# A change to a kernel

A Trainium2 kernel in raw Bass. Each change is traced through the code before it is run; then its result is given, and at the end why.

## The inputs

From the reference program:

~~~python
D_MODEL = 1024
BATCH = 1
SEQ = 256
DEPTH = 2
DEC_BATCH = 8
DEC_SEQ = 4
PAST_LEN = 2048
PAGE_SIZE = 128
N_EVEN = (DEPTH + 1) // 2
N_ODD = DEPTH // 2
CONV_WIDTH = 3
N_HEADS = 16
HEAD_DIM = D_MODEL // N_HEADS
N_KV_HEADS = 4
HEADS_PER_GROUP = N_HEADS // N_KV_HEADS
N_BRANCHES = 3
CMP_BLOCK = 32
SEL_BLOCK = 64
CMP_PER_SEL = SEL_BLOCK // CMP_BLOCK
N_SELECTED = 16
WINDOW = 512
N_BUCKETS = 32
MAX_DISTANCE = 128
D_FF = 2816
N_EXPERTS = 8
TOP_K = 2
D_FF_EXPERT = 1408
PLE_DIM = 256
QB_SEL = 16
QB_WIN = 128
EPS = 1e-6
NSA_Q_COLS = N_HEADS * HEAD_DIM
NSA_KV_COLS = N_BRANCHES * N_KV_HEADS * 2 * HEAD_DIM
NSA_IN = NSA_Q_COLS + NSA_KV_COLS + N_BRANCHES * N_HEADS
FORCED_SCORE = 1e4
NEG = -1e30
kernel_name = "hybrid_conv_nsa_moe_ple_step"
~~~

The reference program's inputs, by name, type and shape:

~~~text
x_prompt: float32 [1, 256, 1024]
x_sample: float32 [8, 4, 1024]
state_conv: float32 [1, 8, 2, 1024]
cache_cmp: float32 [1, 160, 128, 4, 2, 64]
cache_sel: float32 [1, 160, 128, 4, 2, 64]
state_win: float32 [1, 8, 512, 4, 2, 64]
page_table: int32 [8, 16]
p_prompt: float32 [2, 1, 256, 256]
p_sample: float32 [2, 8, 4, 256]
norm_mix: float32 [2, 1024]
norm_ffn: float32 [2, 1024]
norm_ple: float32 [2, 1024]
conv_w_in: float32 [1, 1024, 3072]
conv_w: float32 [1, 3, 1024]
conv_w_out: float32 [1, 1024, 1024]
nsa_w_in: float32 [1, 1024, 2608]
nsa_w_cmp: float32 [1, 32, 4, 2, 64, 64]
nsa_q_norm: float32 [1, 64]
nsa_k_norm: float32 [1, 3, 64]
nsa_w_out: float32 [1, 1024, 1024]
rel_bias: float32 [32, 16]
ffn_w_gate: float32 [1, 1024, 2816]
ffn_w_up: float32 [1, 1024, 2816]
ffn_w_down: float32 [1, 2816, 1024]
moe_router: float32 [1, 1024, 8]
moe_w_gate: float32 [1, 8, 1024, 1408]
moe_w_up: float32 [1, 8, 1024, 1408]
moe_w_down: float32 [1, 8, 1408, 1024]
ple_w_proj: float32 [2, 256, 1024]
ple_w_gate: float32 [2, 1024, 1024]
~~~

## The kernel

This version passes the check below. Parts that the changes do not touch are left out, as marked.

~~~python
import math
from contextlib import ExitStack
import numpy as np
import concourse.bass as bass
from concourse import mybir
D = 1024
T = 288
TP = 256
B = 8
STEPS = 4
C = D // 128
HEADS = 16
GROUPS = 4
R = 4
# ... lines 15 to 17 left out
FE = 1408
FC = FE // 128
EXPERTS = 8
# ... lines 21 to 27 left out
CAP = 96
SPLITS = -(-T // CAP)
MT = 2 * FC
FIXED = EXPERTS - 1
# ... lines 32 to 48 left out
EARLY = [0, 1, 0]
M_SCAT = 2
M_GU = M_SCAT + C
# ... lines 52 to 57 stand in the diff
    for k in range(1, 8):
        o += [(k, L0), (k, L1), (k - 1, T0), (k - 1, T1)]
    o += [(7, T0), (7, T1)]
    return {step: n for n, step in enumerate(o)}
def scatter_turn(c):
    return 4 * (c % 2) + c // 2
def scattered(k):
    return 2 * (k % 4) + k // 4
# ... lines 66 to 101 left out
        last, more = p - 1, p < 3
# ... lines 103 to 147 left out
def trunk(nc, A, O):
# ... lines 149 to 151 left out
    AX = mybir.AxisListType
# ... lines 153 to 157 left out
    with ExitStack() as ctx:
        def sem(name):
            return ctx.enter_context(nc.semaphore(name))
        used = [0]
        def region(name, n):
            t = ctx.enter_context(nc.sbuf_tensor(name, [128, n], f32))
            used[0] += n
            return t
        hT = region("hT", C * T)[:, :].rearrange("p (c t) -> p c t", t=T)
        aT_ = region("aT", C * T)
        aT = aT_[:, :].rearrange("p (c t) -> p c t", t=T)
        gring = region("gring", GS * GT)
        ident = region("ident", 128)
# ... lines 171 to 175 left out
        tri_ = region("tri", 1024)
        tri = tri_[:, :].rearrange("p (i j) -> p i j", j=32)
        vraw = tri_[:, :].rearrange("p (a n) -> p a n", a=2)
        pmask = region("pmask", 16)[:, :].rearrange("p (i n) -> p i n", n=8)
        wgate = region("wgate", C * 48)[:, :].rearrange("p (c n) -> p c n", n=48)
        rout = region("rout", C * 32)[:, :].rearrange("p (c n) -> p c n", n=32)
        esum = region("esum", 8)
        gains = region("gains", 6 * C)
        convw = region("convw", 3 * C)
        state = region("state", C * 16)[:, :].rearrange("p (c b k) -> p c b k", b=B, k=2)
# ... lines 186 to 192 stand in the diff
        tmp = tmp_[:, :].rearrange("p (i t) -> p i t", t=T)
        rs_ = region("rs", 2 * T)
        rs = rs_[:, :].rearrange("p (i t) -> p i t", t=T)
        epsc = region("epsc", 1)
        small = region("small", 416)
        tabC = region("tabC", 256)[:, :].rearrange("p (i n h) -> p i n h", i=2, n=8)
        tS = region("tS", KEYS)
        sample = region("sample", WIN + 4 * 32 + 128 + 2 * B * NB + 4 * 256)
# ... lines 201 to 208 left out
        QN = 11136 + HEADS * 256
        Q = region("Q", QN)
# ... lines 211 to 216 left out
        QB = Q[:, 7296:8832].rearrange("p (r b a m) -> p r b a m", r=3, b=B, a=2)
# ... lines 218 to 230 left out
        X = region("X", 10816)
# ... lines 232 to 246 left out
        S = X[:, 0:KEYS]
# ... lines 248 to 258 left out
        atok = X[:, 0:3072].rearrange("p (i n) -> p i n", i=3)
        at = [3072]
        def taken(n, parts=128):
            at[0] += n
            return X[0:parts, at[0] - n:at[0]]
        ae = taken(C * CAP).rearrange("p (c m) -> p c m", m=CAP)
        pick = taken(3 * CAP).rearrange("p (i m) -> p i m", m=CAP)
        scat = taken(3 * T).rearrange("p (t n) -> p t n", t=3)
        slotn = taken(3 * SPLITS)
# ... lines 268 to 273 stand in the diff
        before = taken(128)
        count = taken(SPLITS * CAP)
        ones1 = taken(128)
        routed = taken(24).rearrange("p (i e) -> p i e", e=8)
        pos1 = taken(24).rearrange("p (i e) -> p i e", e=8)
        NI = EXPERTS * SPLITS
        NX = EXPERTS * (SPLITS - 1)
        xtab = taken(3 * NX + 2 * NI, 1)
        xthr, xe, xs = (xtab[:, NX * i:NX * i + NX] for i in range(3))
        slot1, e0 = (xtab[:, 3 * NX + NI * i:3 * NX + NI * i + NI] for i in range(2))
# ... lines 284 to 289 stand in the diff
        kcp = sg_[:, 256:272].rearrange("p (a n) -> p a n", a=2)
        kcpn = sg_[:, 272:288].rearrange("p (a n) -> p a n", a=2)
        nmps, smps = ([small[:, o:o + 12].rearrange("p (u i r) -> p u i r", u=2, i=2) for o in pair] for pair in ((0, 88), (12, 100)))
        SN = [X[:, KEYS:KEYS + 32], small[:, 48:80]]
# ... lines 294 to 307 left out
        rsm = small[:, 260:263]
        rg = small[:, 264:288].rearrange("p (i e) -> p i e", e=8)
# ... lines 310 to 318 stand in the diff
        psum_full = [sem(f"psum_full{i}") for i in range(PS)]
        psum_drained = [sem(f"psum_drained{i}") for i in range(PS)]
# ... lines 321 to 328 left out
        e_in = [sem(f"e_in{i}") for i in range(FC)]
# ... lines 330 to 333 left out
        moe_full = [sem(f"moe_full{i}") for i in range(MB)]
        moe_drained = [sem(f"moe_drained{i}") for i in range(MB)]
# ... lines 336 to 339 left out
        wcmp_in, lt_in, route_in = sem("wcmp_in"), sem("lt_in"), sem("route_in")
# ... lines 341 to 356 left out
        routed_ready, items_ready, picks_ready, item_cleared = sem("routed_ready"), sem("items_ready"), sem("picks_ready"), sem("item_cleared")
        down_used, silu_ready = sem("down_used"), sem("silu_ready")
        slots_ready, slots_out, slots_in, scat_ready = sem("slots_ready"), sem("slots_out"), sem("slots_in"), sem("scat_ready")
        stored, rows_stored = sem("stored"), sem("rows_stored")
        gathered = [sem(f"gathered{i}") for i in range(2)]
# ... lines 362 to 367 left out
        def full(eng, label, e=0, k=0):
            eng.wait_ge(psum_full[(RES[label] + k) % PS], turn(label, e, k) + 1)
        def drained(eng, label, e=0, k=0):
            eng.wait_ge(psum_drained[(RES[label] + k) % PS], turn(label, e, k) + 1)
        def bank_free(eng, label, e=0, k=0):
            if RES[label] + k >= PS:
                eng.wait_ge(psum_drained[(RES[label] + k) % PS], turn(label, e, k))
        def fill(ins, label, k=0):
            ins.then_inc(psum_full[(RES[label] + k) % PS], 1)
# ... lines 377 to 387 stand in the diff
            return banks[(m_base + q) % PS] if q < PS else pbanks[q - PS]
        def m_full(eng, i, k):
            eng.wait_ge(moe_full[m_place(i, k) % MB], m_turn(i, k) + 1)
        def m_drained(eng, i, k):
            eng.wait_ge(moe_drained[m_place(i, k) % MB], m_turn(i, k) + 1)
        def m_free(eng, i, k):
            q = m_place(i, k) % MB
            if not (isinstance(i, int) and m_turn(i, k) == 0):
                eng.wait_ge(moe_drained[q], m_turn(i, k))
            elif q < PS:
                for label in list(RES)[m_base + 2 - PS:m_base + 2]:
                    if (RES[label] - m_base - q) % PS == 0:
                        drained(eng, label)
            else:
                eng.wait_ge(pbank_drained[q - PS], len(PN))
        def m_fill(ins, i, k):
            ins.then_inc(moe_full[m_place(i, k) % MB], 1)
        def m_drain(ins, i, k):
            ins.then_inc(moe_drained[m_place(i, k) % MB], 1)
# ... lines 407 to 419 left out
        def g_arrived(eng, label, e=0, k=0):
# ... lines 421 to 431 left out
        def g_released(eng, label, e=0):
            kind = label[0]
# ... lines 434 to 459 left out
        def update_of(kind, c):
            return [None, ("co", c), None, ("pp", 0, c), ("wo", c)][kind]
        def h_updated(eng, kind, c, more=0):
            if kind == 0:
                return
            if kind == 2:
                drained(eng, ("db", c // 2))
            elif kind == 5:
                m_drained(eng, (more + 2,), M_SCAT + scatter_turn(c))
            else:
# ... lines 470 to 477 stand in the diff
            o = 4 * DT * (j % 2) + DT * i
            return gring[:, o:o + DT]
        def down_arrived(eng, j, i):
            eng.wait_ge(d_in[4 * (j % 2) + i], 16 * (j // 2 + 1))
        def page(eng, b, i):
            return eng.value_load(ptab[0:1, b * PAGES + i:b * PAGES + i + 1], min_val=0, max_val=POOL - 1)
        def half_pages(eng, b, h, first, arrived):
# ... lines 485 to 487 left out
            for i in range(first, first + 4):
                src = A["cache_cmp"][bass.ds(page(eng, b, PAGES // 2 * h + i), 1), :, :].rearrange("a p n -> (a p) n")
                o = HALF_AT[k] + 512 * i
                eng.dma_start(Q[:, o:o + 512], src).then_inc(arrived[k], 16)
        def four_pages(eng, label, arrived):
            kind, p, t, b2 = label
# ... lines 494 to 500 left out
        def _(sp):
            sp.dma_start(ptab[:, :], A["page_table"]).then_inc(ptab_in, 16)
            for i in range(4):
                sp.dma_start(hT[:, 2 * i:2 * i + 2, :], A["x"][:, 2 * i:2 * i + 2, :]).then_inc(x_in[i], 16)
            g_labels = list(GN)
            def g_load(label, src, more=0):
# ... lines 507 to 509 left out
                sp.dma_start(gslot(label)[:, :], src).then_inc(g_in[n % GS], 16)
# ... lines 511 to 519 left out
            sp.wait_ge(ptab_in, 16)
            early_pages(0)
            late_pages(0)
            for k in range(4):
                sp.dma_start(wc[:, 32 * k:32 * k + 32, :], A["w_cmp"][:, 32 * k:32 * k + 32, :]).then_inc(wcmp_in, 16)
# ... lines 525 to 539 left out
            for j in range(C // 2):
                for i, (e, c) in enumerate(((0, 2 * j), (1, 2 * j), (0, 2 * j + 1), (1, 2 * j + 1))):
# ... lines 542 to 546 left out
                    sp.dma_start(down_tile(j, i), A["dense_down"][e, c]).then_inc(d_in[4 * (j % 2) + i], 16)
# ... lines 548 to 561 left out
            for label in GN:
                if label[0] in ("sk", "sv") and label[3] == 0:
                    four_pages(sp, label, g_in)
                elif label[0] in ("wk", "wv"):
                    kind, p, b2 = label
                    g_load(label, A["win_" + kind[1]][2 * p + b2])
            g_load(("pp", 1, 0), A["ple_proj"][1, 0])
            for c in range(C):
                g_load(("wo", c), A["nsa_out"][c])
# ... lines 571 to 577 stand in the diff
            def gate_up_loads(i, e, first, last):
                for k in range(first, last):
                    n = GN[("m", k)]
                    if k >= GS:
                        g_released(sp, ("m", k - GS), i)
                    elif isinstance(i, int) and i == 0:
                        g_released(sp, g_labels[n - GS])
                    else:
                        g_released(sp, ("m", k - GS + MT), i - 1)
                    sp.dma_start(gslot(("m", k))[:, :], expert_tile(e, k)).then_inc(g_in[n % GS], 16)
            def down_loads(i, e):
                for f in range(FC):
                    if isinstance(i, int) and i == 0:
                        full(sp, ("wo", C - 1) if f == FC - 1 else ("po", 7))
                    elif f < FC - 1:
                        sp.wait_ge(down_used, f + 1 + (FC - 1) * (i - 1))
                    else:
                        m_full(sp, i - 1, M_DOWN + 2)
                    sp.dma_start(tiles[f], expert_tile(e, 2 * FC + f)).then_inc(e_in[f], 16)
# ... lines 597 to 600 left out
            for i in range(FIXED):
                item_loads(i, i)
            extra, more = item_count(sp)
            with sp.Fori(0, extra) as x:
                item_loads(x + FIXED, item_value(sp, 0, x + FIXED, EXPERTS - 1))
            ple_loads(1, more + 1)
            sp.wait_ge(rows_stored, 16 * 4)
# ... lines 608 to 614 stand in the diff
            def early_pages(b):
                half_pages(pool, b, EARLY[b % 3], 4, c_pool_in)
            def late_pages(b):
# ... lines 618 to 624 left out
            for t in range(STEPS):
                for b2 in range(2):
                    dst = lt[32 * t:32 * t + 32, 64 * b2 + t:64 * b2 + 64:4]
                    pool.dma_start(dst, A["rel_bias"][:, :], allow_slow_non_contiguous=True).then_inc(lt_in, 16)
# ... lines 629 to 645 left out
            for dst, name in ((bo32[:, :], "bo32"), (fold[:, :], "fold"), (rsum[:, :], "rsum"), (wgate, "wgate"), (rout[:, :, 0:8], "rout"),
                              (pmask, "pmask"), (pT, "p"), (esum[:, :], "esum")):
                pool.dma_start(dst, A[name]).then_inc(rest_in, 16)
            drained(pool, ("bv",))
            pool.dma_start(bias_rows, bvs[:, 0:ROW].unsqueeze(1).to_broadcast([HEADS, 128, ROW])).then_inc(bias_moved, 16)
# ... lines 651 to 659 left out
            for b in range(B):
                n = (WIN - STEPS) * 512
                src = A["state_win"][b, STEPS:WIN, :].rearrange("s n -> (s n)").rearrange("(a n) -> a n", a=16)
                dst = O["win_old"][b].rearrange("s n -> (s n)").rearrange("(a n) -> a n", a=16)
                pool.dma_start(dst, src).then_inc(win_stored, 16)
            for f in range(FC):
                if f == 0:
                    pool.wait_ge(hff_ready, FC)
                pool.tensor_tensor(hff_sums[0][:, f, :], hff[:, f, HT:T], hff[:, f, 0:HT], ALU.subtract).then_inc(hff_sums_ready, 1)
                pool.wait_ge(hff_ready, FC + f + 1)
                pool.wait_ge(hff_sums_ready, 4 * f + 1)
                pool.tensor_tensor(hff[:, f, HT:T], hff[:, FC + f, HT:T], hff[:, f, HT:T], ALU.subtract).then_inc(hff_sums_ready, 1)
                pool.tensor_tensor(hff_sums[1][:, f, :], hff[:, FC + f, HT:T], hff_sums[0][:, f, :],
                                   ALU.subtract).then_inc(hff_sums_ready, 1)
                pool.wait_ge(hff_sums_ready, 4 * f + 3)
                pool.tensor_tensor(hff_sums[2][:, f, :], hff[:, FC + f, 0:HT], hff_sums[1][:, f, :],
                                   ALU.subtract).then_inc(hff_sums_ready, 1)
# ... lines 677 to 702 left out
            def masked_table(p):
# ... lines 704 to 706 left out
                for t in range(4):
                    if p:
                        full(pool, ("pt", p - 1, 2 + t))
                    dst = S[:, 512 * t:512 * t + 512].rearrange("p (k m) -> p k m", k=8)
                    src = tS[:, 512 * t:512 * t + 512].rearrange("p (k m) -> p k m", k=8)
                    blocks = blkm[:, 8 * t:8 * t + 8].unsqueeze(2).to_broadcast([128, 8, 64])
                    pool.tensor_tensor(dst, src, blocks, ALU.add).then_inc(table_masked, 1)
# ... lines 714 to 720 left out
            for i in range(3):
                n = 128 if i < 2 else 32
# ... lines 723 to 733 stand in the diff
            pool.wait_ge(slots_ready, 4)
            for i in range(1, FIXED):
                if i > 2:
# ... lines 737 to 742 stand in the diff
            def chain(ins):
                step[0] += 1
                ins.then_inc(act_step, 1)
            for dst, name in ((ones[:, :], "ones"), (gains[:, :], "gains"), (convw[:, :], "convw"), (state, "state")):
                act.dma_start(dst, A[name]).then_inc(first_in, 16)
            for dst, name in ((ident[:, :], "ident"), (bones[:, :], "bones"), (gq[:, :], "gq"), (gk[:, :], "gk")):
                act.dma_start(dst, A[name]).then_inc(ident_in, 16)
# ... lines 750 to 752 left out
            def rstd(dst, src, label, more=0):
                full(act, label, more)
                drain(act.activation(dst, src, ACT.Ln, bias=epsc[:, :]), label)
                drained(act, label, more)
                act.activation(dst, dst, ACT.Exp, scale=-0.5).then_inc(rstd_ready, 1)
# ... lines 758 to 772 left out
            def norm_square(i, c, more=0):
# ... lines 774 to 776 left out
                act.activation(sqs[i][:, c, :], hT[:, c, :], ACT.Square).then_inc(sq_ready, 1)
# ... lines 778 to 840 left out
            def times_gain(i, c, more=0):
                h_updated(act, i, c, more)
                act.activation(aT[:, c, :], hT[:, c, :], ACT.Copy, scale=gains[:, C * i + c:C * i + c + 1]).then_inc(a_ready, 1)
# ... lines 844 to 874 left out
            for i, dst in enumerate((vtok[:, 0, :], vtok[:, 1, :], sg_[:, 0:512])):
                full(act, ("vt", i))
                drain(act.activation(dst, bank(("vt", i))[:, :], ACT.Copy), ("vt", i))
# ... lines 878 to 1024 left out
            def tokens(k):
# ... lines 1026 to 1028 left out
                drain(act.activation(atok[0:n, i, 512 * h:512 * h + 512], bank(("at", k))[0:n, :], ACT.Copy), ("at", k))
            tokens(0)
            act.wait_ge(rmax_ready, 1)
            for i in range(3):
# ... lines 1033 to 1039 stand in the diff
                    m_drain(act.activation(ae[:, 4 * h:4 * h + 4, :],
                                           m_bank(i, h)[:, 0:4 * CAP].rearrange("p (c m) -> p c m", m=CAP), ACT.Copy), i, h)
                for f in range(FC):
                    m_full(act, i, M_GU + f)
                    if f == 0 and not (isinstance(i, int) and i == 0):
                        m_drained(act, i - 1, M_GU + FC - 1)
# ... lines 1046 to 1054 stand in the diff
            act.preload_act_table_set(both)
            for c in range(C):
                times_gain(5, scattered(c), more)
            for c in range(C):
                norm_square(5, scattered(c), more)
# ... lines 1060 to 1062 left out
        def _(dve):
            step = [0]
            def chain(ins):
                step[0] += 1
                ins.then_inc(dve_step, 1)
            def settled():
                dve.wait_ge(dve_step, step[0])
# ... lines 1070 to 1121 left out
            def add_to_h(label, c, e=0, k=0):
                full(dve, label, e, k)
                drain(dve.tensor_tensor(hT[:, c, :], hT[:, c, :], bank(label, k)[:, 0:T], ALU.add), label, k)
# ... lines 1125 to 1149 left out
            def aT_differences():
# ... lines 1151 to 1153 left out
                dve.tensor_tensor(t1, low[:, :, HT:T], low[:, :, 0:HT], ALU.subtract).then_inc(aT_sums_ready, 1)
                dve.wait_ge(aT_sums_ready, 1)
                dve.tensor_tensor(low[:, :, HT:T], high[:, :, HT:T], low[:, :, HT:T], ALU.subtract).then_inc(aT_sums_ready, 1)
                dve.tensor_tensor(t2, high[:, :, HT:T], t1, ALU.subtract).then_inc(aT_sums_ready, 1)
                dve.wait_ge(aT_sums_ready, 3)
                dve.tensor_tensor(t4, high[:, :, 0:HT], t2, ALU.subtract).then_inc(aT_sums_ready, 1)
# ... lines 1160 to 1266 left out
            def ple(layer, more=0):
                for c in range(C):
# ... lines 1269 to 1273 left out
                    drain(dve.tensor_tensor(hT[:, c, :], hT[:, c, :], s, ALU.add), ("pp", layer, c))
                    if layer == 0 and c >= 2:
                        add_squares(3, c - 1)
            def last_ple():
                scaled_by(("norm", 5))
                for c in range(C):
# ... lines 1280 to 1285 left out
                    dve.tensor_tensor(hT[:, c, :], hT[:, c, :], s, ALU.add).then_inc(h_done, 1)
# ... lines 1287 to 1306 left out
            for r in range(3):
                for a in range(2):
                    for g2 in range(2):
                        h = slice(64 * g2, 64 * g2 + 64)
                        dst = QB[h, r, :, a, 16 * g2:16 * g2 + 16].rearrange("p b (r t) -> p b r t", r=R)
# ... lines 1312 to 1357 left out
            def prompt_scale(k):
# ... lines 1359 to 1363 left out
                gates = gtok[:, 0:2, :].rearrange("p i (r h) -> p i r h", h=16)[:, :, :, head:head + R + 1:R]
# ... lines 1365 to 1368 left out
                dve.tensor_tensor(Scp, Scp, pmask.unsqueeze(1).to_broadcast([128, 2, 2, 8]), ALU.mult).then_inc(pscaled, 1)
# ... lines 1370 to 1389 left out
            def sample_out(p):
                full(dve, ("pvt", p))
                for a in range(2):
                    for g2 in range(2):
                        h = slice(64 * g2, 64 * g2 + 64)
                        src = bank(("pvt", p))[h, 0:128].rearrange("p (b a g r t) -> p a g r b t", b=2, a=2, g=2, r=R)[:, a, g2]
                        dst = oT[h, 4 * a:4 * a + 4, TP + 8 * p:TP + 8 * p + 8].rearrange("p r (b t) -> p r b t", b=2)
# ... lines 1397 to 1545 left out
            dve.memset(atok[:, 2, :], 0.0).then_inc(atok_cleared, 1)
            for c in range(C):
                add_to_h(("wo", c), c)
                if c >= 2:
# ... lines 1550 to 1555 stand in the diff
            full(dve, ("rt",))
            chain(dve.tensor_copy(rl[:, 0:2, :], bank(("rt",))[:, 0:16].rearrange("p (i e) -> p i e", i=2)))
            drain(dve.tensor_copy(rl[0:32, 2, :], bank(("rt",))[0:32, 16:24]), ("rt",))
            settled()
            drained(dve, ("rt",))
            chain(dve.tensor_reduce(rmx[:, :], rl, AX.X, ALU.max))
# ... lines 1562 to 1574 left out
            dve.tensor_scalar(routed, rk, 1.5, None, ALU.is_lt).then_inc(routed_ready, 1)
# ... lines 1576 to 1583 left out
            dve.tensor_tensor(rg, rg, rsm[:, :].unsqueeze(2).to_broadcast([128, 3, 8]), ALU.mult).then_inc(slots_ready, 1)
            full(dve, ("pos",))
            pos = bank(("pos",))
            dve.scalar_tensor_tensor(pos1[:, 0:2, :], pos[:, 0:16].rearrange("p (i e) -> p i e", i=2), 1.0,
                                     routed[:, 0:2, :], ALU.add, ALU.mult).then_inc(slots_ready, 1)
            dve.scalar_tensor_tensor(pos1[0:32, 2, :], pos[0:32, 16:24], 1.0, routed[0:32, 2, :], ALU.add,
                                     ALU.mult).then_inc(slots_ready, 1)
            def expert_picks(i, e, split):
# ... lines 1592 to 1595 left out
                for k in range(3):
                    n = 128 if k < 2 else 32
                    dve.tensor_scalar(pick[0:n, k, :], numbers[0:n], pos1[0:n, k, column], None,
                                      ALU.is_equal).then_inc(picks_ready, 1)
            def row_numbers():
                for e in range(1, FIXED):
                    settled()
                    chain(dve.scalar_tensor_tensor(chosen[0:CAP, :], posb[0:CAP, :, e], slot_of_row[0:CAP, :], token_number[0:CAP, :],
                                                   ALU.is_equal, ALU.mult))
                    settled()
# ... lines 1606 to 1611 stand in the diff
                    m_full(dve, i, M_SCAT + k)
                    m_drain(dve.tensor_tensor(h, h, m_bank(i, M_SCAT + k)[:, 0:T], ALU.add), i, M_SCAT + k)
            def expert_products(i, e, split):
                column = slice(e, e + 1) if isinstance(e, int) else bass.ds(e, 1)
                for f in range(FC):
                    dve.wait_ge(sig_ready, HALVES * FC + f + 1 + FC * i)
                    g = m_bank(i, M_GU + f)
# ... lines 1619 to 1635 stand in the diff
                drained(dve, ("pos",))
# ... lines 1637 to 1643 stand in the diff
                settled()
                chain(dve.scalar_tensor_tensor(okey, okey, float(EXPERTS + 1), over, ALU.add, ALU.mult))
                settled()
                chain(dve.tensor_tensor(ohit, okey.unsqueeze(1).to_broadcast([1, NI, NX]),
                                        slot1.unsqueeze(2).to_broadcast([1, NI, NX]), ALU.is_equal))
                settled()
                for row, value in enumerate((xe, xs)):
                    chain(dve.tensor_tensor(oval, ohit, value.unsqueeze(1).to_broadcast([1, NI, NX]), ALU.mult))
                    settled()
                    chain(dve.tensor_reduce(items_f[:, NI * row:NI * row + NI], oval, AX.X, ALU.add))
                    settled()
                chain(dve.tensor_tensor(items_f[:, 0:NI], items_f[:, 0:NI], e0, ALU.add))
# ... lines 1656 to 1670 stand in the diff
                split = item_value(dve, 1, x + FIXED, SPLITS - 1)
                expert_picks(x + FIXED, e, split)
                expert_adds(x + FIXED)
                expert_products(x + FIXED, e, split)
            expert_adds((more + 2,))
            for c in range(1, C - 1):
                add_squares(5, c, scattered(c))
            last_ple()
        @block.tensor
        def _(pe):
# ... lines 1681 to 1799 left out
            def dense_out(j):
# ... lines 1801 to 1805 left out
                def product(dst, w, x, kind=None):
                    for f in range(FC):
                        if kind is not None:
                            pe.wait_ge(hff_sums_ready, 4 * f + kind)
# ... lines 1810 to 1813 left out
                pe.wait_ge(hff_ready, FC)
# ... lines 1815 to 1990 left out
            def rows(b2, a):
# ... lines 1992 to 2165 left out
            for k in range(6):
                i, h, n = k // 2, k % 2, 128 if k < 4 else 32
                bank_free(pe, ("at", k))
                for c in range(4):
# ... lines 2170 to 2176 stand in the diff
                terms = [(ones1[:, 0:n], routed[:, j, :]) for j in range(min(i, 2))]
                terms += [(before[0:n, 0:n], routed[0:n, i, :])] if i < 3 else [(ones1[0:32, :], routed[0:32, 2, :])]
                for j, (w, r) in enumerate(terms):
                    ins = pe.matmul(bank(("pos",))[0:n, 8 * i:8 * i + 8], w, r, start=j == 0, stop=j == len(terms) - 1)
# ... lines 2181 to 2187 stand in the diff
                        m_free(pe, i, M_SCAT + 4 * h + j)
                    for t in range(3):
                        for j in range(4):
                            r = slice(32 * j, 32 * j + 32)
                            ins = pe.matmul(m_bank(i, M_SCAT + 4 * h + j)[:, 0:T], ye[r, t, 128 * h:128 * h + 128], scat[r, t, :],
                                            start=t == 0, stop=t == 2)
                            if t == 2:
                                m_fill(ins, i, M_SCAT + 4 * h + j)
            def gathered_rows(i):
                pe.wait_ge(gathered[i % 2], 16 * ((i + 1) // 2))
# ... lines 2198 to 2203 left out
            def picked_rows(i, turn):
                for h in range(2):
                    m_free(pe, i, h)
                    for c in range(4 * h, 4 * h + 4):
                        for k in range(3):
                            if c == 0:
                                pe.wait_ge(picks_ready, k + 1 + 3 * turn)
                            for w in range(2):
                                ins = pe.matmul(m_bank(i, h)[64 * w:64 * w + 64, CAP * (c % 4):CAP * (c % 4) + CAP],
# ... lines 2213 to 2229 stand in the diff
                for f in range(FC):
                    m_free(pe, i, M_GU + f)
                    for u in range(2):
                        g_arrived(pe, ("m", 0), i, 2 * f + u)
                        for c in range(C):
                            for w in range(2):
                                o = 128 * c + 64 * w
# ... lines 2237 to 2242 stand in the diff
                    if f:
                        m_drained(pe, i, M_GU + f)
                    pe.wait_ge(e_in[f], 16 * (i + 1))
                    for t in range(3):
                        for j in range(4):
                            ins = pe.matmul(m_bank(i, M_DOWN + t)[32 * j:32 * j + 32, 0:256],
                                            he[:, f, 32 * t:32 * t + 32], tiles[f][:, 256 * j:256 * j + 256],
                                            start=f == 0, stop=f == FC - 1)
                        if f == FC - 1:
                            m_fill(ins, i, M_DOWN + t)
                    if f < FC - 1:
                        ins.then_inc(down_used, 1)
            for i in range(FIXED):
                expert_matmuls(i)
            extra, more = item_count(pe)
            with pe.Fori(0, extra) as x:
# ... lines 2259 to 2265 stand in the diff
                last_gate(c, more)
                if c == 0:
                    for k in range(1, C):
                        m_drained(pe, (more + 2,), M_SCAT + k)
                elif c == 1:
                    norm_of_sum(5)
def constants():
# ... lines 2273 to 2283 left out
    k["esum"] = (row[:, None] % 32 == np.arange(8)[None, :]).astype(f)
    i = np.arange(32)
    k["tri"] = np.ascontiguousarray(np.broadcast_to((i[None, :] < i[:, None]).astype(f), (128, 32, 32)))
    q = np.arange(256).reshape(2, 128).T
    k["pmask"] = (q[:, :, None] >= np.arange(8) * 32 + 31).astype(f)
    k["before"] = np.triu(np.ones((128, 128), f), 1)
    k["count"] = np.tile(np.arange(1, SPLITS * CAP + 1, dtype=f), (128, 1))
    s, e = np.divmod(np.arange(EXPERTS * (SPLITS - 1)), EXPERTS)
# ... lines 2292 to 2297 stand in the diff
    oh = np.zeros((BUCKETS + 1, OHL), f)
    oh[np.where(dist < 0, BUCKETS, bucket(dist)), np.arange(OHL)] = 1
    k["ohr"] = np.ascontiguousarray(oh[:, ::-1])
    t = np.arange(STEPS)[:, None]
    new = np.tile(np.arange(STEPS), B)
    ends = np.tile((np.arange(NB) + 1) * 32 - 1, 2)
    rel = np.concatenate([KEYS + t - np.arange(KEYS), KEYS + t - (KEYS - WIN + np.arange(WIN)),
                          np.maximum(t - new, 0), KEYS + t - ends], axis=1)
# ... lines 2306 to 2314 left out
def kernel(x_prompt, x_sample, state_conv, cache_cmp, cache_sel, state_win, page_table, p_prompt, p_sample, norm_mix,
# ... lines 2316 to 2327 left out
        return np.stack([g, u], axis=1).reshape(2 * g.shape[0], 128, -1)
# ... lines 2329 to 2383 left out
    for name, shape in outs.items():
        O[name] = nc.dram_tensor("out_" + name, shape, mybir.dt.float32, kind="ExternalOutput").ap()
# ... lines 2386 to 2404 left out
~~~

## The check

Each version is built for the chip and then run in the instruction-level simulator with its race detector on. The run must end, and the outputs must be finite and agree with the reference within bounds. A version can fail by a data race, a semaphore race, a deadlock, NaN or inf, wrong values, a read of memory that it has not written, or a refusal by the build. The simulator fills memory that was never written with NaN and refuses most reads of bytes that still belong to an earlier tile.

## Change 1, to the kernel above

~~~diff
--- before.py
+++ after.py
@@ -52,6 +52,8 @@
 M_DOWN = M_GU + FC
 MR = M_DOWN + 3
 MB = PS + 2
+M_SUM = MR
+STORED = FIXED - 1
 VALUES_AT = [(), (0, 1), (2,), (3,)]
 def prompt_steps():
     o = [(0, L0), (0, L1)]
@@ -186,7 +188,8 @@
         gq = region("gq", 1)
         gqs = region("gqs", 1)
         gk = region("gk", 3)
-        pT = region("pT", 2 * 2 * T)[:, :].rearrange("p (l k t) -> p l k t", l=2, k=2)
+        pT_ = region("pT", 2 * 2 * T)
+        pT = pT_[:, :].rearrange("p (l k t) -> p l k t", l=2, k=2)
         sg_ = region("sg", 2 * T)
         sg = sg_[:, :].rearrange("p (i t) -> p i t", t=T)
         tmp_ = region("tmp", 2 * T)
@@ -268,6 +271,7 @@
         rows_in = [taken(D), taken(D)]
         slot_of_row, row_number = taken(1), taken(FIXED)
         token_number, chosen = sg_[:, T:2 * T], tmp_[:, 0:T]
+        first_row = taken(STORED)
         he = taken(FC * CAP).rearrange("p (f m) -> p f m", m=CAP)
         sige = taken(FC * CAP).rearrange("p (f m) -> p f m", m=CAP)
         ye = taken(3 * 256).rearrange("p (t n) -> p t n", t=3)
@@ -284,6 +288,10 @@
         over, okey, items_f = taken(NX, 1), taken(NX, 1), taken(2 * NI + 2, 1)
         osq, ohit, oval = (Q[0:1, 9856 + o:9856 + o + n * NX].rearrange("p (i j) -> p i j", j=NX) for o, n in ((0, NX), (NX * NX, NI), ((NX + NI) * NX, NI)))
         assert at[0] <= 10816
+        out_row = Q[:, 10880:10880 + 3 * STORED].rearrange("p (i e) -> p i e", e=STORED)
+        out_hit = Q[:, 10900:10900 + 3 * STORED].rearrange("p (i e) -> p i e", e=STORED)
+        out_rows, out_gates, out_sum = Q[:, 10920:10926], Q[:, 10930:10936], Q[:, 10940:10943]
+        rows_out = [[aT_[:, 0:D], aT_[:, D:2 * D]], [tri_[:, :], pT_[:, 0:D]], [Q[:, 9856:9856 + D], rows_in[1]]]
         posb = Q[:, 4096:4096 + 8 * T].rearrange("p (n e) -> p n e", e=8)
         rgb = Q[:, 4096 + 8 * T:4096 + 16 * T].rearrange("p (n e) -> p n e", e=8)
         vcp = sg_[0:8, 0:256]
@@ -310,9 +318,11 @@
         cmp8 = [tmp_[:, 192 * i:192 * i + 192].rearrange("p (k i j) -> p k i j", k=3, j=8) for i in range(2)]
         ptab = ctx.enter_context(nc.sbuf_tensor("ptab", [1, B * PAGES], mybir.dt.int32))
         items = ctx.enter_context(nc.sbuf_tensor("items", [1, 2 * NI + 2], mybir.dt.int32))
+        out_index = ctx.enter_context(nc.sbuf_tensor("out_index", [128, 6], mybir.dt.int32))
         row_index = ctx.enter_context(nc.sbuf_tensor("row_index", [128, FIXED], mybir.dt.int32))
         by_token = nc.dram_tensor("by_token", (2, 3 * 128, 8), f32, kind="Internal").ap()
         token_rows = nc.dram_tensor("token_rows", (T, D), f32, kind="Internal").ap()
+        expert_rows = nc.dram_tensor("expert_rows", (1 + STORED * CAP, D), f32, kind="Internal").ap()
         bias_rows = nc.dram_tensor("bias_rows", (HEADS, 128, ROW), f32, kind="Internal").ap()
         pbanks = [ctx.enter_context(nc.psum_tensor(f"pbank{i}", [128, 512], f32)) for i in range(2)]
         banks = [ctx.enter_context(nc.psum_tensor(f"bank{i}", [128, 512], f32)) for i in range(PS)]
@@ -377,11 +387,17 @@
         def drain(ins, label, k=0):
             ins.then_inc(psum_drained[(RES[label] + k) % PS], 1)
         def m_place(i, k):
-            return k - C if isinstance(i, int) and i == 0 and k >= M_SCAT else k
+            if not isinstance(i, int) or k < M_SCAT:
+                return k
+            if i == FIXED - 1 and k >= M_SUM:
+                return M_GU + FC - C + k - M_SUM
+            return k if i == FIXED - 1 and k >= M_DOWN else k - C
         def m_turn(i, k):
             if isinstance(i, tuple):
-                return MR // MB * i[0] - 1
-            return m_place(i, k) // MB if isinstance(i, int) and i == 0 else MR // MB * i - 1 + k // MB
+                return MR // MB * i[0] + 1 - (MR // MB - 2) * FIXED
+            if isinstance(i, int):
+                return 2 * i + m_place(i, k) // MB
+            return MR // MB * i + 1 - (MR // MB - 2) * FIXED + k // MB
         m_base = RES[("pg", 1, 0)] - 2
         def m_bank(i, k):
             q = m_place(i, k) % MB
@@ -470,8 +486,8 @@
                 drained(eng, update_of(kind, c), more)
         def item_count(eng):
             eng.wait_ge(items_ready, 1)
-            return (eng.value_load(items[0:1, 2 * NI:2 * NI + 1], min_val=1, max_val=NI - FIXED),
-                    eng.value_load(items[0:1, 2 * NI + 1:2 * NI + 2], min_val=EXPERTS - 2, max_val=NI - 2))
+            extra = eng.value_load(items[0:1, 2 * NI:2 * NI + 1], min_val=1, max_val=NI - FIXED)
+            return extra, eng.value_load(items[0:1, 2 * NI + 1:2 * NI + 2], min_val=1, max_val=NI - FIXED) + FIXED - 2
         def item_value(eng, row, i, top):
             return eng.value_load(items[0:1, bass.ds(i + NI * row, 1)], min_val=0, max_val=top)
         def down_tile(j, i):
@@ -571,7 +587,8 @@
             g_load(("pp", 1, 1), A["ple_proj"][1, 1])
             drained(sp, ("wo", 0))
             for dst, name in ((before[:, :], "before"), (count[:, :], "count"), (xtab, "xtab"), (slotn[:, :], "slotn"),
-                              (slot_of_row, "slot_of_row"), (token_number, "token_number")):
+                              (slot_of_row, "slot_of_row"), (token_number, "token_number"),
+                              (first_row, "first_row")):
                 sp.dma_start(dst, A[name]).then_inc(route_in, 16)
             def expert_tile(e, k):
                 return A["moe"][e, k] if isinstance(e, int) else A["moe"][bass.ds(e, 1), k].rearrange("a p n -> (a p) n")
@@ -608,7 +625,7 @@
             for c in range(C):
                 sp.wait_ge(h_done, c + 1)
                 sp.dma_start(O["h"][:, c, :], hT[:, c, :]).then_inc(stored, 16)
-            sp.wait_ge(stored, 16 * C)
+            sp.wait_ge(stored, 16 * (C + 4 * STORED))
             sp.wait_ge(win_stored, 16 * B)
         @block.gpsimd
         def _(pool):
@@ -723,11 +740,12 @@
                 for h in range(2):
                     drained(pool, ("at", 2 * i + h))
                 pool.dma_start(token_rows[128 * i:128 * i + n, :], atok[0:n, i, :]).then_inc(slots_out, 16)
+            pool.dma_start(expert_rows[0:1, :], atok[127:128, 2, :]).then_inc(slots_out, 16)
             pool.wait_ge(slots_ready, 3)
             for k, table in enumerate((pos1, rg)):
                 pool.dma_start(by_token[k, 0:256].rearrange("(i p) e -> p i e", p=128), table[:, 0:2, :]).then_inc(slots_out, 16)
                 pool.dma_start(by_token[k, 256:T], table[0:32, 2, :]).then_inc(slots_out, 16)
-            pool.wait_ge(slots_out, 16 * 7)
+            pool.wait_ge(slots_out, 16 * 8)
             for k, wide in enumerate((posb, rgb)):
                 src = bass.AP(by_token.tensor, k * 3 * 128 * 8, [[0, 128], [1, 8 * T]])
                 pool.dma_start(wide.rearrange("p n e -> p (n e)"), src).then_inc(slots_in, 16)
@@ -737,6 +755,14 @@
                     m_full(pool, i - 2, 1)
                 pool.indirect_dma_start(rows_in[i % 2][0:CAP, :], None, token_rows[:, :],
                                         bass.IndirectOffsetOnAxis(ap=row_index[0:CAP, i:i + 1], axis=0)).then_inc(gathered[i % 2], 16)
+            pool.wait_ge(slots_ready, 5)
+            m_full(pool, FIXED - 1, 1)
+            pool.wait_ge(stored, 16 * 4 * STORED)
+            for g in range(3):
+                n = 128 if g < 2 else 32
+                for k in range(2):
+                    pool.indirect_dma_start(rows_out[g][k][0:n, :], None, expert_rows[:, :],
+                                            bass.IndirectOffsetOnAxis(ap=out_index[0:n, 2 * g + k:2 * g + k + 1], axis=0)).then_inc(gathered[k], 16)
         @block.scalar
         def _(act):
             step = [0]
@@ -1033,7 +1059,7 @@
                 act.activation(rg[:, i, :], rl[:, i, :], ACT.Exp, bias=rmx[:, i:i + 1]).then_inc(rexp_ready, 1)
             for k in range(1, 6):
                 tokens(k)
-            act.wait_ge(item_cleared, 1)
+            act.wait_ge(item_cleared, 2)
             def expert_acts(i):
                 for h in range(2):
                     m_full(act, i, h)
@@ -1046,9 +1072,19 @@
                     act.activation(sige[:, f, :], m_bank(i, M_GU + f)[:, 0:CAP], ACT.Sigmoid).then_inc(sig_ready, 1)
                 for t in range(3):
                     m_full(act, i, M_DOWN + t)
+                    if t == 0 and isinstance(i, int) and i:
+                        act.wait_ge(stored, 16 * 4 * i)
                     m_drain(act.activation(ye[:, t, :], m_bank(i, M_DOWN + t)[:, 0:256], ACT.Copy), i, M_DOWN + t)
+            def rows_kept(i):
+                for t in range(3):
+                    m_drained(act, i, M_DOWN + t)
+                for j in range(4):
+                    dst = expert_rows[1 + CAP * i:1 + CAP * i + CAP, 256 * j:256 * j + 256]
+                    act.dma_start(dst.rearrange("(t r) n -> r t n", r=32), ye[32 * j:32 * j + 32, :, :]).then_inc(stored, 16)
             for i in range(FIXED):
                 expert_acts(i)
+                if i < STORED:
+                    rows_kept(i)
             extra, more = item_count(act)
             with act.Fori(0, extra) as x:
                 expert_acts(x + FIXED)
@@ -1550,6 +1586,7 @@
                     add_squares(4, c - 1)
             norm(4)
             dve.memset(ones1[:, :], 1.0).then_inc(routed_ready, 1)
+            dve.memset(pos1[:, 2, :], 0.0).then_inc(item_cleared, 1)
             dve.memset(pick[:, 2, :], 0.0).then_inc(item_cleared, 1)
             chain(dve.memset(rl, 0.0))
             settled()
@@ -1606,6 +1643,44 @@
                     chain(dve.tensor_reduce(row_number[0:CAP, e:e + 1], chosen[0:CAP, :], AX.X, ALU.add))
                 settled()
                 dve.tensor_copy(row_index[0:CAP, 1:FIXED], row_number[0:CAP, 1:FIXED]).then_inc(slots_ready, 1)
+            def out_numbers():
+                p1 = pos1[:, :, 0:STORED]
+                chain(dve.scalar_tensor_tensor(out_row, p1, float(CAP) + 0.5, p1, ALU.is_lt, ALU.mult))
+                settled()
+                chain(dve.scalar_tensor_tensor(out_hit, out_row, 0.0, first_row.unsqueeze(1).to_broadcast([128, 3, STORED]),
+                                               ALU.is_gt, ALU.mult))
+                settled()
+                chain(dve.tensor_tensor(out_row, out_row, out_hit, ALU.add))
+                settled()
+                chain(dve.tensor_reduce(out_sum, out_row, AX.X, ALU.add))
+                rows, gates = (t.rearrange("p (i k) -> p i k", k=2) for t in (out_rows, out_gates))
+                chain(dve.tensor_reduce(rows[:, :, 0], out_row, AX.X, ALU.max))
+                settled()
+                chain(dve.tensor_tensor(rows[:, :, 1], out_sum, rows[:, :, 0], ALU.subtract))
+                settled()
+                for k in range(2):
+                    chain(dve.tensor_tensor(out_hit, out_row, rows[:, :, k].unsqueeze(2).to_broadcast([128, 3, STORED]), ALU.is_equal))
+                    settled()
+                    chain(dve.tensor_tensor(out_hit, out_hit, rg[:, :, 0:STORED], ALU.mult))
+                    settled()
+                    chain(dve.tensor_reduce(gates[:, :, k], out_hit, AX.X, ALU.add))
+                    settled()
+                dve.tensor_copy(out_index[:, :], out_rows).then_inc(slots_ready, 1)
+            def rows_added(g):
+                n = 128 if g < 2 else 32
+                a, b = rows_out[g]
+                for k in range(2):
+                    dve.wait_ge(gathered[k], 16 * (3 + 3))
+                chain(dve.tensor_scalar(a[0:n, :], a[0:n, :], out_gates[0:n, 2 * g:2 * g + 1], None, ALU.mult))
+                settled()
+                dve.scalar_tensor_tensor(a[0:n, :], b[0:n, :], out_gates[0:n, 2 * g + 1:2 * g + 2], a[0:n, :],
+                                         ALU.mult, ALU.add).then_inc(picks_ready, 1)
+            def sums_added():
+                i = FIXED - 1
+                for k in range(C):
+                    h = hT[:, scattered(k), :]
+                    m_full(dve, i, M_SUM + k)
+                    m_drain(dve.tensor_tensor(h, h, m_bank(i, M_SUM + k)[:, 0:T], ALU.add), i, M_SUM + k)
             def expert_adds(i):
                 for k in range(C):
                     h = hT[:, scattered(k), :]
@@ -1619,17 +1694,20 @@
                     dve.tensor_tensor(sige[:, f, :], sige[:, f, :], g[:, 0:CAP], ALU.mult).then_inc(silu_ready, 1)
                     dve.wait_ge(silu_ready, f + 1 + FC * i)
                     m_drain(dve.tensor_tensor(he[:, f, :], sige[:, f, :], g[:, CAP:2 * CAP], ALU.mult), i, M_GU + f)
-                    if f == 5:
+                    if f == 5 and isinstance(i, int) and i == 0:
                         dve.wait_ge(slots_in, 16 * 2)
+                        row_numbers()
+                        out_numbers()
+                    if isinstance(i, int) and i == FIXED - 1 and f in (5, 7, 9):
+                        rows_added(f // 2 - 2)
+                    if f == 5 and not (isinstance(i, int) and i < STORED):
                         for t in range(3):
                             slot = slotn[:, t:t + 1] if isinstance(split, int) else slotn[:, bass.ds(split * 3 + t, 1)]
                             dve.scalar_tensor_tensor(scat[:, t, :], posb[:, :, column].rearrange("p n e -> p (n e)"), slot,
                                                      rgb[:, :, column].rearrange("p n e -> p (n e)"),
                                                      ALU.is_equal, ALU.mult).then_inc(scat_ready, 1)
-                        if isinstance(i, int) and i == 0 and t == 2:
-                            row_numbers()
             def item_table():
-                dve.wait_ge(route_in, 16 * 6)
+                dve.wait_ge(route_in, 16 * 7)
                 drain(dve.tensor_tensor(over.rearrange("p (s e) -> p s e", e=8),
                                         pos[0:1, 24:32].unsqueeze(1).to_broadcast([1, SPLITS - 1, 8]),
                                         xthr.rearrange("p (s e) -> p s e", e=8), ALU.is_gt), ("pos",))
@@ -1637,7 +1715,7 @@
                 chain(dve.tensor_tensor(osq, over.unsqueeze(1).to_broadcast([1, NX, NX]), tri[0:1, 0:NX, 0:NX], ALU.mult))
                 chain(dve.tensor_reduce(okey[:, 0:1], over, AX.X, ALU.add))
                 settled()
-                for j, n in enumerate((EXPERTS - FIXED, EXPERTS - 2)):
+                for j, n in enumerate((EXPERTS - FIXED, EXPERTS - FIXED)):
                     chain(dve.tensor_scalar(items_f[:, 2 * NI + j:2 * NI + j + 1], okey[:, 0:1], float(n), None, ALU.add))
                 settled()
                 chain(dve.tensor_reduce(okey, osq, AX.X, ALU.add))
@@ -1656,15 +1734,13 @@
                 settled()
                 dve.tensor_copy(items[:, :], items_f).then_inc(items_ready, 1)
             dve.wait_ge(slots_ready, 3)
-            dve.wait_ge(item_cleared, 1)
-            dve.wait_ge(route_in, 16 * 6)
+            dve.wait_ge(item_cleared, 2)
+            dve.wait_ge(route_in, 16 * 7)
             expert_picks(0, 0, 0)
+            item_table()
             for i in range(FIXED):
-                if i:
-                    expert_adds(i)
-                else:
-                    item_table()
                 expert_products(i, i, 0)
+            sums_added()
             extra, more = item_count(dve)
             with dve.Fori(0, extra) as x:
                 e = item_value(dve, 0, x + FIXED, EXPERTS - 1)
@@ -2170,7 +2246,7 @@
                     ins = pe.transpose(bank(("at", k))[0:n, 128 * c:128 * c + 128], aT[:, 4 * h + c, 128 * i:128 * i + n], ident[:, :])
                 fill(ins, ("at", k))
             pe.wait_ge(routed_ready, 2)
-            pe.wait_ge(route_in, 16 * 6)
+            pe.wait_ge(route_in, 16 * 7)
             bank_free(pe, ("pos",))
             for i in range(4):
                 n = 32 if i == 2 else 128
@@ -2181,7 +2257,7 @@
             fill(ins, ("pos",))
             for k in range(6):
                 drained(pe, ("at", k))
-            pe.wait_ge(item_cleared, 1)
+            pe.wait_ge(item_cleared, 2)
             def scatter(i):
                 for h in range(2):
                     for j in range(4):
@@ -2213,17 +2289,27 @@
                                                 atok[:, k, 128 * c + 64 * w:128 * c + 64 * w + 64],
                                                 pick[:, k, :], start=k == 0, stop=k == 2)
                     m_fill(ins, i, h)
+            def rows_transposed(i):
+                pe.wait_ge(picks_ready, 6)
+                for k in range(C):
+                    m_free(pe, i, M_SUM + k)
+                    c = scattered(k)
+                    for g in range(3):
+                        n = 128 if g < 2 else 32
+                        ins = pe.transpose(m_bank(i, M_SUM + k)[:, 128 * g:128 * g + n], rows_out[g][0][0:n, 128 * c:128 * c + 128],
+                                           ident[0:n, 0:n])
+                    m_fill(ins, i, M_SUM + k)
             def expert_matmuls(i):
                 if not isinstance(i, int):
-                    picked_rows(i, i - FIXED + 1)
+                    picked_rows(i, i - FIXED + 2)
                 elif i:
                     gathered_rows(i)
                 else:
                     picked_rows(i, 0)
-                if not (isinstance(i, int) and i == 0):
+                if not isinstance(i, int):
                     for t in range(3):
                         m_drained(pe, i - 1, M_DOWN + t)
-                    pe.wait_ge(scat_ready, 3 * i)
+                    pe.wait_ge(scat_ready, 3 * i - 3 * STORED)
                     scatter(i)
                 for h in range(2):
                     m_drained(pe, i, h)
@@ -2237,6 +2323,8 @@
                                 ins = pe.matmul(m_bank(i, M_GU + f)[64 * w:64 * w + 64, CAP * u:CAP * u + CAP],
                                                 gslot(("m", 0), 2 * f + u)[:, o:o + 64], ae[:, c, :], start=c == 0, stop=c == C - 1)
                     m_fill(ins, i, M_GU + f)
+                if isinstance(i, int) and i == FIXED - 1:
+                    rows_transposed(i)
                 for t in range(3):
                     m_free(pe, i, M_DOWN + t)
                 for f in range(FC):
@@ -2259,7 +2347,7 @@
                 expert_matmuls(x + FIXED)
             for t in range(3):
                 m_drained(pe, more + 1, M_DOWN + t)
-            pe.wait_ge(scat_ready, 3 * more + 6)
+            pe.wait_ge(scat_ready, 3 * more + 6 - 3 * STORED)
             scatter((more + 2,))
             m_drained(pe, (more + 2,), M_SCAT)
             for c in range(C):
@@ -2292,6 +2380,7 @@
     slot = np.arange(EXPERTS * SPLITS)
     k["slotn"] = (np.arange(128)[:, None] % 32 + 32 * np.arange(3 * SPLITS)[None, :] + 1).astype(f)
     k["slot_of_row"] = np.arange(1, 129, dtype=f)[:, None]
+    k["first_row"] = np.tile(CAP * np.arange(STORED, dtype=f), (128, 1))
     k["token_number"] = np.tile(np.arange(T, dtype=f), (128, 1))
     k["xtab"] = np.concatenate([CAP * (s + 1), e, s + 1, slot + 1, np.where(slot < EXPERTS, slot, 0)]).astype(f)[None]
     dist = np.arange(OHL) - 255
~~~

### Trace

1. Hunks in order.
- Constants: M_SUM = MR, STORED = 6.
- `pT_` names the storage of pT. `first_row = taken(STORED)` is added in X.
- New Q scratch is `out_row`, `out_hit`, `out_rows`, `out_gates`, `out_sum`. `rows_out` aliases aT_, tri_, pT_, Q and rows_in[1].
- New tensors: `out_index` (int32) and DRAM `expert_rows`.
- `m_place`/`m_turn` are rewritten. `item_count` loads the same kind of value and adds FIXED - 2.
- route_in goes to 7 loads, slots_out to 8, item_cleared to 2, `stored` to 32 DMAs, and slots_ready gains a 5th increment.
- Pool: six output gathers. ACT: `rows_kept` for items 0..5.
- DVE: pos1 memset, `out_numbers`, `rows_added`, `sums_added`; `expert_adds` is dropped for items 1..6; scat is built only from item 6.
- PE: `rows_transposed`; scatter only for loop items; new scat_ready and picks counts.

2. Space in X. 3072, ae 3840, pick 4128, scat 4992, slotn 5001, rows_in 7049, slot_of_row and row_number 7057, first_row 7063, he 8119, sige 9175, ye 9943, before 10071, count 10359, ones1 10487, routed and pos1 10535, xtab 10631, over/okey/items_f (16+16+50) 10713. The assertion is `<= 10816`, so it holds. Q has 15232 columns; the scratch ends at 10943.

3. Bank map. Eight PSUM banks of 2 KiB make PS = 6 and MB = 8; M_GU = 10, M_DOWN = 21, MR = 24. Items 0..5 take places 0,1, then GU 2..12, then DOWN 13..15: 16 places, two turns, starting at 2i. Item 6 takes 0,1, GU 2..12, SUM 13..20, DOWN 21..23: turns 12, 13, 14. Loop item 7 gives 3*7+1-7 = 15, contiguous. The final tuple gives 3*i-6, one past the last item's turns, right for places 2..9 because no pick fills precede it. Each bank is filled and drained once per turn.

4. Is a register-valued `i - 1` wrong for item 6, whose GU places differ? `m_drained(act, i - 1, M_GU + FC - 1)` at item 7 uses place 20: bank 4, value 15. In item 6 that is SUM 7, drained by `sums_added()` before the DVE loop. GU 10 (place 12) is drained earlier, so the wait is only stronger. DOWN places 21..23 agree in both forms. The body of `g_released` is left out; a GU fill wait there would likewise move to a later item-6 fill, and those fills need no item-7 load.

5. Item 6 deadlock? DVE at f = 5 waits for `gathered[k]` at 96. Pool needs slots_ready 5 (DVE item 0), m_full(6,1), and stored 384, which ACT's DMAs for items 0..5 supply. None needs DVE beyond f = 5. f = 5, 7, 9 give g = 0, 1, 2. PE waits picks_ready 6 = 3 + 3. SUM 7 needs place 12 (GU 10) drained, and GU 10 was filled before the transposes. DOWN needs SUM 0..2 drained, which comes after DVE's f = 10. No cycle.

6. Waits lost with `expert_adds(i)` and the scatter. DVE rewrites he[f] after sig_ready, which follows GU f of item i, which PE issues after the previous item's DOWN. The Trainium skill's TensorE page says matmuls complete in program order, so the old he is read out. At f = 0 PE has no direct he wait, but m_free(DOWN) needs places 5,6,7 (GU 3..5) drained for items 0..5, and SUM for item 6. Both cover he[0].

7. ye. ACT overwrites it in item i after stored reaches 64*i, the sum of all DMAs issued by then, so no partial count can satisfy it. `rows_kept` first waits for all three ye drains. Item 6 waits 384. Item 7's DOWN follows scatter(7), which reads item 6's ye, on PE.

8. Are the saved rows right? ye[32j+r, t] is slot 32t+r, columns 256j onward; the destination "(t r) n -> r t n" matches. Row = 1+96i+slot. `out_row` = pos + 96e with pos one-based gives the same row. The largest is 576 in a tensor of 577 rows. All 96 rows of each of six experts are written.

9. Row 0 comes from atok[127,2,:]. The memset zeroes the tile and `tokens` writes only partitions 0..31; the pool waits for ("at",4) and ("at",5) drained. slots_out totals 3+1+4 = 8.

10. Two picks per token. Max and sum minus max are distinct nonzero rows when both experts are below 6. With one, the second is row 0; its gate may collect other rg values, even that of an overflowed expert, but multiplies zeros. Overflow and experts 6, 7 go through scat. No contribution is lost or doubled.

11. pos1[:,2,:] outside 32 partitions is now read by `out_numbers`. The new memset writes it first; the partial rewrite comes after `settled()` waits on later DVE instructions, and DVE is a strict FIFO. rg and pos1 are covered by slots_ready 3, first_row by route_in 7. Every dependent pair in `out_numbers` has `settled()` between.

12. Reused buffers. The gathers start after m_full(6,1). rows_in[1] was last read for item 5; aT was read by the at transposes, earlier on PE. tri's last read, in `item_table`, precedes slots_ready 5, as do the osq/ohit/oval reads in Q[9856:10880]. Is pT layer 1 still needed by the last PLE? pT_[:,0:1024] overwrites it. The tiles ("pp",1,0) and ("pp",1,1) are loaded just ahead of the expert ring, and expert 0's loads wait for their release, so the projection has consumed p before item 0's loads complete. The matmul lines themselves are left out. The placement of `tiles` is left out too; a tile in tri_ or Q[9856:10880] would already have clashed with `item_table`, and pT_ had no flat name.

13. Gather counts. Items 2,4,6 and 1,3,5 give 48 each; three more each give 96. PE's item 6 wait of 48 is met before any output gather is issued. rows_in[0], which item 6 reads, is not overwritten.

14. Scatter counts. Item 7 waits 3*7-18 = 3, item 6's three. The final wait 3*more-12 equals 3*(more+2-6). Picks at item 7: turn 2, values 7..9. `more` is over+1+5 = over+6, the old value. Final stored is 16*(8+24).

15. Transposes. SUM k writes 128+128+32 = 288 columns in one bank, with ident[0:n,0:n]; DVE adds them to hT chunk scattered(k), the chunk transposed. The next add to that chunk comes after PE has waited on a later SUM drain. Operands are fp32, with start partition 0.

16. Weighing. Counts, turns and row numbers close. The riskiest new access is the gather into pT_[:,0:D] and aT_; it is closed by `m_full(pool, FIXED - 1, 1)` together with the ring release of the ("pp",1,·) tiles. The residual risk lies in omitted lines, namely the tiles placement and other tenants of Q near 10880. The forecast is that it passes.

Verdict before the run: it passes the check (chance of passing: 80 in 100).

### Result

The version passed the check. It also gave the right result on a Trainium2 chip.

## Why change 1 passed

A near version failed with a semaphore race:

~~~text
SemaphoreRace: Pool (I-6860) increments semaphore 252:gathered0 from 48 to 64 and is not ordered after PE (I-19228)'s wait for it >= 48, which can be met by Pool (I-6854) (incremented it to 48) and also by this update: on hardware the wait may pass after either.
~~~

From that version to this one (the hunks that bear on the fault; 6 others are left out):

~~~diff
--- before.py
+++ after.py
@@ -757,5 +757,5 @@
                                         bass.IndirectOffsetOnAxis(ap=row_index[0:CAP, i:i + 1], axis=0)).then_inc(gathered[i % 2], 16)
             pool.wait_ge(slots_ready, 5)
-            m_full(pool, FIXED - 2, 1)
+            m_full(pool, FIXED - 1, 1)
             pool.wait_ge(stored, 16 * 4 * STORED)
             for g in range(3):
@@ -1671,5 +1671,5 @@
                 a, b = rows_out[g]
                 for k in range(2):
-                    dve.wait_ge(gathered[k], 16 * (3 + g + 1))
+                    dve.wait_ge(gathered[k], 16 * (3 + 3))
                 chain(dve.tensor_scalar(a[0:n, :], a[0:n, :], out_gates[0:n, 2 * g:2 * g + 1], None, ALU.mult))
                 settled()
~~~

The easiest thing to break was the reuse of `gathered[0]` and `gathered[1]` by the output gathers. Items 2, 4 and 6 bring `gathered[0]` to 48, and PE waits for that in `gathered_rows(6)`. The output gathers then raise it to 64, 80 and 96.

The line that keeps this sound is `m_full(pool, FIXED - 1, 1)`. Bank 1 of item 6 is filled only after PE has passed its wait for 48, so the first output increment is ordered behind that wait.

The near version had `m_full(pool, FIXED - 2, 1)`. It proves only that item 5, which uses `gathered[1]`, has been read. The message names Pool's increment of `gathered0` from 48 to 64 against PE's wait for 48, which matches that line.

The rule comes from the message: an increment that could meet a wait which does not count it must be ordered after that wait, or after the increments that the wait counts. The DMA skill page gives the hardware reason: two DMAs in flight on one semaphore can fill each other's count.

The near version's DVE wait `16 * (3 + g + 1)` likely broke the same rule, since Pool issues all six gathers with no wait between them. No message names it. This version waits for the full total, `16 * (3 + 3)` = 96, before touching any row.

The trace in hindsight. The forecast was right. Step 13 decided it: "PE's item 6 wait of 48 is met before any output gather is issued", with step 12 supplying `m_full(6,1)`. The recounted turns, space total (10713), stored rows (576) and semaphore totals hold.

Step 15 is false in one case: "after PE has waited on a later SUM drain". SUM 7 is the last; PE waits for its own drain, place 20, in item 7's scatter at place 4.

Step 12's release of the ("pp",1,·) tiles, its pT lifetime and the `tiles` placement rest on left-out lines, as does step 4's `g_released`. The passing run, with the right result on the chip, answers those doubts for this version. Step 16 ranked the pT and aT_ overwrite as riskiest; the near failure was the shared count.

To carry over. When further DMAs are added to a semaphore that already counts earlier ones, check that the first new increment is ordered after every engine's wait on the old counts, or after the increments that such a wait counts, and that a wait among unordered new DMAs asks for their full total.
